# A change to a kernel

A Trainium2 kernel in Tile. Each change is traced through the code before it is run; then its result is given, and at the end why.

## The inputs

From the reference program:

~~~python
D_MODEL = 1024
BATCH = 1
SEQ = 512
DEPTH = 2
D_BRANCH = 512
D_MIX = 3 * D_BRANCH
A_HEADS = 4
A_QK_DIM = 64
A_V_DIM = 2 * A_QK_DIM
A_QK_COLS = A_HEADS * 2 * A_QK_DIM
A_V_COLS = A_HEADS * A_V_DIM
B_HEADS = 4
B_QK_DIM = 64
B_V_DIM = 128
B_QK_COLS = B_HEADS * B_QK_DIM
B_V_COLS = B_HEADS * B_V_DIM
RET_CHUNK = 128
ROPE_BASE = 10000.0
C_GROUPS = 4
C_GROUP_DIM = D_BRANCH // C_GROUPS
POOL_WINDOWS = (2, 4, 8, 16)
NUM_BUCKETS = 32
MAX_DISTANCE = 128
Q_BLOCK = 128
EPS = 1e-6
COLUMN_SIZES = (A_QK_COLS, A_QK_COLS, A_V_COLS, D_BRANCH,
                B_QK_COLS, B_QK_COLS, B_V_COLS, D_BRANCH,
                D_BRANCH, D_BRANCH)
D_IN = 2 * A_QK_COLS + A_V_COLS + 2 * B_QK_COLS + B_V_COLS + 4 * D_BRANCH
kernel_name = "hybrid_diffattn_retention_pool_encoder"
_drawn_inputs = setup_inputs
def setup_inputs(seed: int = 0) -> dict:
    key = jax.random.key(seed)
    ks = jax.random.split(key, 11)
    x = jax.random.normal(ks[0], (BATCH, SEQ, D_MODEL), jnp.float32)
    norm_w = 1.0 + 0.05 * jax.random.normal(ks[1], (DEPTH, D_MODEL), jnp.float32)
    w_in = jax.random.normal(ks[2], (DEPTH, D_MODEL, D_IN), jnp.float32) * D_MODEL ** -0.5
    diff_lambda = 0.1 * jax.random.normal(ks[3], (DEPTH, 4, A_QK_DIM), jnp.float32)
    diff_subln_w = 1.0 + 0.05 * jax.random.normal(ks[4], (DEPTH, A_V_DIM), jnp.float32)
    e = jnp.stack([5.0 + jnp.arange(B_HEADS, dtype=jnp.float32),
                   5.5 + jnp.arange(B_HEADS, dtype=jnp.float32)])
    ret_decay_logit = (jnp.log(jnp.power(2.0, e) - 1.0)[None]
                       + 0.05 * jax.random.normal(ks[5], (DEPTH, 2, B_HEADS), jnp.float32))
    pool_w = jax.random.normal(ks[6], (DEPTH, C_GROUPS, C_GROUP_DIM, C_GROUP_DIM), jnp.float32) * C_GROUP_DIM ** -0.5
    pool_scale = 0.5 + 0.1 * jax.random.normal(ks[7], (DEPTH, D_BRANCH), jnp.float32)
    w_out = jax.random.normal(ks[8], (DEPTH, D_MIX, D_MODEL), jnp.float32) * D_MIX ** -0.5
    rel_bias = 0.1 * jax.random.normal(ks[9], (NUM_BUCKETS, A_HEADS), jnp.float32)
    final_norm_w = 1.0 + 0.05 * jax.random.normal(ks[10], (D_MODEL,), jnp.float32)
    return {'x': x, 'norm_w': norm_w, 'w_in': w_in, 'diff_lambda': diff_lambda,
            'diff_subln_w': diff_subln_w, 'ret_decay_logit': ret_decay_logit,
            'pool_w': pool_w, 'pool_scale': pool_scale, 'w_out': w_out,
            'rel_bias': rel_bias, 'final_norm_w': final_norm_w}
def setup_inputs(seed=0):
    import zlib
    import numpy as np
    out = dict(_drawn_inputs(seed))
    spreads = {}
    factors = {'diff_lambda': 4.214, 'diff_subln_w': 3.336}
    for name, (base, spread) in spreads.items():
        noise = np.random.default_rng([zlib.crc32(name.encode()), seed]).standard_normal(out[name].shape)
        drawn = base * np.exp(spread * noise) if base else spread * noise
        out[name] = __import__('jax').numpy.asarray(drawn.astype(out[name].dtype))
    for name, factor in factors.items():
        out[name] = (out[name] * factor).astype(out[name].dtype)
    return out
~~~

## The kernel

This version passes the check below.

~~~python
import math
from contextlib import ExitStack
import numpy as np
import concourse.bass as bass
import concourse.tile as tile
from concourse import mybir
from concourse._compat import with_exitstack
from concourse.masks import make_identity
F32 = mybir.dt.float32
F32R = mybir.dt.float32r
AF = mybir.ActivationFunctionType
ALU = mybir.AluOpType
AX = mybir.AxisListType
P = 128
S = 512
D = 1024
KD = D // P
NT = S // P
DEPTH = 2
EPS = 1e-6
WINDOWS = (2, 4, 8, 16)
AQ, AK, AV, AG, BQ, BK, BV, BG, CU, CG = 0, 512, 1024, 1536, 2048, 2304, 2560, 3072, 3584, 4096
WBUFS = 5
PADL = 8
UW = PADL + S + 8
ORDER = "bv bqk0 bqk1 bg0 B0 cu0 cg0 bg1 B1 Cy0 cu1 cg1 bg2 B2 Cy1 cu2 cg2 bg3 B3 Cy2 cu3 cg3 qk0 av ag0 qk1 ag1 A0 Cy3 oC0 oC1 Am0 qk2 ag2 A1 Am1 qk3 ag3 A2 Am2 A3 oB0 oB1 oP0 oP1 Am3 oQ0 oQ1".split()
HIGH = {"A": 400, "Am": 400, "B": 0}
@with_exitstack
def trunk(ctx: ExitStack, tc: tile.TileContext, ins: dict, out: bass.AP):
    nc = tc.nc
    x_d = ins["x"][0]
    w_in, w_out = ins["w_in"], ins["w_out"]
    pool = ctx.enter_context(tc.tile_pool(name="sb", bufs=1))
    psum = ctx.enter_context(tc.tile_pool(name="ps", bufs=1, space=bass.MemoryType.PSUM))
    dram = ctx.enter_context(tc.tile_pool(name="dr", bufs=1, space=bass.MemoryType.DRAM))
    def sb(tag, shape, bufs=1, dt=F32, name=None):
        return pool.tile(list(shape), dt, tag=tag, bufs=bufs, name=name or tag)
    def bank(tag, bufs):
        return psum.tile([P, S], F32, tag=tag, bufs=bufs, name=tag)
    def pj():
        return bank("pj", 3)
    def lgp():
        return bank("lg", 2)
    def tpp():
        return bank("tp", 2)
    def ovp():
        return bank("ov", 1)
    def soft():
        return sb("soft", [P, S], 4)
    def ttile(shape=(P, 1024), dt=F32):
        return sb("T", shape, 4, dt)
    def mixed(tag):
        return sb(tag, [P, 2, S], 4, F32R)
    xt = [sb(f"x{t}", [P, D]) for t in range(NT)]
    def load_bcast(row):
        t = sb("wbc", [P, D])
        nc.sync.dma_start(t, row.partition_broadcast(P))
        return t
    nc.sync.dma_start(xt[0], x_d[0:P, :])
    nw = load_bcast(ins["norm_w"][0])
    ident = sb("ident", [P, P])
    make_identity(nc, ident)
    neghalf = sb("neghalf", [P, 4])
    nc.vector.memset(neghalf, -0.5)
    def g_cols(l, c):
        return [w_in[l, :, c:c + P].rearrange("(k p) c -> p k c", p=P)]
    def g_tok(l, c):
        return [w_in[l, g * 256:(g + 1) * 256, c:c + 512].rearrange("(k p) c -> p k c", p=P) for g in range(4)]
    def g_out(l, e0, half):
        return [w_out[l, e0 + g * 256:e0 + (g + 1) * 256, half * 512:(half + 1) * 512]
                .rearrange("(k p) c -> p k c", p=P) for g in range(2)]
    def unit_granules(l, u):
        if u in ("bv", "av"):
            return g_tok(l, BV if u == "bv" else AV)
        kind, i = u[:-1], int(u[-1])
        if kind in ("bg", "ag", "cu", "cg"):
            return g_cols(l, {"bg": BG, "ag": AG, "cu": CU, "cg": CG}[kind] + i * P)
        if kind == "bqk":
            return g_cols(l, BQ + i * P) + g_cols(l, BK + i * P)
        if kind == "qk":
            return g_cols(l, AQ + i * P) + g_cols(l, AK + i * P)
        if kind in ("oA", "oB", "oC"):
            return g_out(l, {"oA": 0, "oB": 512, "oC": 1024}[kind], i)
        if kind in ("oP", "oQ"):
            return g_out(l, 0, i)[0 if kind == "oP" else 1:][:1]
        return []
    granules = [g for l in range(DEPTH) for u in ORDER for g in unit_granules(l, u)]
    wt = []
    wstate = [0]
    def emit_granule():
        src = granules[len(wt)]
        shp = [P, src.shape[1], src.shape[2]]
        raw = sb("wraw", shp, 2)
        nc.sync.dma_start(raw, src)
        hi = sb("wh", shp, WBUFS, F32R)
        nc.scalar.copy(hi, raw)
        lo = sb("wl", shp, WBUFS, F32R)
        nc.vector.tensor_tensor(lo, raw, hi.bitcast(F32), op=ALU.subtract)
        wt.append((hi, lo))
    def take(n):
        i = wstate[0]
        wstate[0] += n
        while len(wt) < min(i + WBUFS, len(granules)):
            emit_granule()
        return wt[i:i + n]
    DUP = nc.gpsimd
    def split(dh, dl, src):
        nc.scalar.copy(dh, src)
        nc.vector.tensor_tensor(dl, src, dh.bitcast(F32), op=ALU.subtract)
    def rms_rows(t, wb, dst):
        st = sb("st", [P, 2], 4)
        nc.scalar.activation(dst, xt[t], AF.Square, accum_out=st[:, 0:1])
        nc.vector.tensor_scalar(st[:, 0:1], st[:, 0:1], 1.0 / D, EPS, op0=ALU.mult, op1=ALU.add)
        nc.gpsimd.tensor_tensor(st[:, 1:2], st[:, 0:1], neghalf[:, 0:1], op=ALU.pow)
        nc.vector.scalar_tensor_tensor(dst, xt[t], st[:, 1:2], wb, op0=ALU.mult, op1=ALU.mult)
    def transpose4(src, step=None):
        tp = tpp()
        for j in range(4):
            blk = src[:, j::4] if step else src[:, j * P:(j + 1) * P]
            nc.tensor.transpose(tp[:, j * P:(j + 1) * P], blk, ident)
        return tp.rearrange("p (j c) -> p j c", j=4)
    def norm_tile(t, wb, hh, hl):
        xs = ttile()
        rms_rows(t, wb, xs)
        for b in range(2):
            tv = transpose4(xs[:, b * 512:(b + 1) * 512])
            split(hh[:, b * 4:b * 4 + 4, t * P:(t + 1) * P], hl[:, b * 4:b * 4 + 4, t * P:(t + 1) * P], tv)
    def mm3(ps, lh, ll, rh, rl, first, last):
        nc.tensor.matmul(ps, lh, rh, start=first, stop=False)
        nc.tensor.matmul(ps, lh, rl, start=False, stop=False)
        nc.tensor.matmul(ps, ll, rh, start=False, stop=last)
    def mm_stacked(ps, qk, m, cols):
        nc.tensor.matmul(ps, qk[:, m, cols], qk[:, 2 + 2 * m, :], start=True, stop=False)
        nc.tensor.matmul(ps, qk[:, m, cols], qk[:, 3 + 2 * m, :], start=False, stop=True)
    def proj_tok(ps, gs, hh, hl, t):
        for k in range(KD):
            wh, wl = gs[k // 2]
            mm3(ps, hh[:, k, t * P:(t + 1) * P], hl[:, k, t * P:(t + 1) * P],
                wh[:, k % 2, :], wl[:, k % 2, :], k == 0, k == KD - 1)
    def proj_T(hh, hl):
        (wh, wl), = take(1)
        ps = pj()
        for k in range(KD):
            mm3(ps, wh[:, k, :], wl[:, k, :], hh[:, k, :], hl[:, k, :], k == 0, k == KD - 1)
        return ps
    def gate(hh, hl):
        ps = proj_T(hh, hl)
        g = sb("gate", [P, S], 2)
        nc.scalar.activation(g, ps, AF.Tanh, scale=0.5)
        nc.vector.scalar_tensor_tensor(g, g, 1.0, ps, op0=ALU.add, op1=ALU.mult)
        return g
    def stack_halves(dst, slots, src, scale, dup):
        for m in range(2):
            a, b = slice(64 * m, 64 * m + 64), slice(64 - 64 * m, P - 64 * m)
            s0 = slots + (2 * m if dup else m)
            hi = dst[a, s0, :]
            lo = dst[a, s0 + 1, :] if dup else dst[b, s0, :]
            if scale is None:
                split(hi, lo, src[a, :])
            else:
                nc.scalar.activation(hi, src[a, :], AF.Copy, scale=scale)
                nc.vector.scalar_tensor_tensor(lo, src[a, :], scale, hi.bitcast(F32), op0=ALU.mult, op1=ALU.subtract)
            if dup:
                DUP.tensor_copy(dst[b, s0:s0 + 2, :], dst[a, s0:s0 + 2, :].bitcast(F32))
    def headnorm(ov, scale, g):
        o = sb("hn", [P, S], 1)
        nc.scalar.copy(o, ov)
        og = sb("og", [P, S], 1)
        nc.vector.scalar_tensor_tensor(og, ov, scale, g, op0=ALU.mult, op1=ALU.mult)
        tv = transpose4(o, step=4)
        st = sb("st4", [P, 8], 2)
        for j in range(4):
            nc.scalar.activation(o[:, j * P:(j + 1) * P], tv[:, j, :], AF.Square, accum_out=st[:, j:j + 1])
        nc.vector.tensor_scalar(st[:, 0:4], st[:, 0:4], 1.0 / P, EPS, op0=ALU.mult, op1=ALU.add)
        nc.gpsimd.tensor_tensor(st[:, 4:8], st[:, 0:4], neghalf, op=ALU.pow)
        row = dram.tile([S], F32, tag="row", bufs=4, name="row")
        nc.sync.dma_start(row.rearrange("(p j) -> p j", j=4), st[:, 4:8])
        rb = o
        nc.sync.dma_start(rb, row.partition_broadcast(P))
        nc.vector.tensor_tensor(og, og, rb, op=ALU.mult)
        return og
    def out_half(ms, half, after=None):
        ne = len(ms)
        gs = take(ne // 2)
        for t in range(NT):
            ps = pj()
            for e in range(ne):
                wh, wl = gs[e // 2]
                mm3(ps, ms[e][:, 0, t * P:(t + 1) * P], ms[e][:, 1, t * P:(t + 1) * P],
                    wh[:, e % 2, :], wl[:, e % 2, :], e == 0, e == ne - 1)
            xs = xt[t][:, half * 512:(half + 1) * 512]
            nc.vector.tensor_tensor(xs, xs, ps, op=ALU.add)
            if after is not None:
                after(t)
    lam_t = [sb(f"lam{l}", [P, 1]) for l in range(DEPTH)]
    cols = sb("cols", [P, 10])
    gdram = dram.tile([4, 1024], F32, tag="gd", name="gd")
    ddram = dram.tile([8, 1024], F32, tag="dd", name="dd")
    edge = sb("edge", [P, 26])
    cosT = sb("cos", [P, S])
    sinT = sb("sin", [P, S])
    def small_tables():
        for q in range(4):
            nc.sync.dma_start(cosT[32 * q:32 * q + 32, :], ins["c_cos"])
            nc.sync.dma_start(sinT[32 * q:32 * q + 32, :], ins["c_sin"][q % 2])
        dec = sb("dec", [8, 16])
        z = dec[:, 0:2]
        for l in range(DEPTH):
            for d in range(2):
                nc.sync.dma_start(dec[4 * l:4 * l + 4, d:d + 1], ins["ret_decay_logit"][l, d].unsqueeze(1))
        az = dec[:, 2:4]
        nc.vector.tensor_scalar(az, z, -1.0, None, op0=ALU.mult)
        nc.vector.tensor_tensor(az, az, z, op=ALU.max)
        y = dec[:, 4:6]
        nc.scalar.activation(y, az, AF.Exp, scale=-1.0)
        s = dec[:, 6:8]
        nc.vector.tensor_scalar(s, y, 2.0, None, op0=ALU.add)
        nc.vector.reciprocal(s, s)
        nc.vector.tensor_tensor(s, s, y, op=ALU.mult)
        s2 = dec[:, 8:10]
        nc.vector.tensor_tensor(s2, s, s, op=ALU.mult)
        acc = dec[:, 10:12]
        nc.vector.memset(acc, 1.0 / 21.0)
        for k in range(9, -1, -1):
            nc.vector.tensor_tensor(acc, acc, s2, op=ALU.mult)
            nc.vector.tensor_scalar(acc, acc, 1.0 / (2 * k + 1), None, op0=ALU.add)
        nc.vector.tensor_tensor(acc, acc, s, op=ALU.mult)
        lg = dec[:, 12:14]
        nc.vector.tensor_scalar(lg, z, 0.0, None, op0=ALU.min)
        nc.vector.scalar_tensor_tensor(lg, acc, -2.0, lg, op0=ALU.mult, op1=ALU.add)
        nb = dec[:, 14:15]
        nc.vector.tensor_scalar(nb, lg[:, 1:2], -1.0, None, op0=ALU.mult)
        dist = ttile()
        nc.sync.dma_start(dist[0:8, :], ins["c_dist"].partition_broadcast(8))
        arg = ttile()
        nc.vector.tensor_scalar(arg[0:8, :], dist[0:8, :], lg[:, 0:1], None, op0=ALU.mult)
        nc.vector.scalar_tensor_tensor(arg[0:8, :], dist[0:8, :], nb, arg[0:8, :], op0=ALU.mult, op1=ALU.min)
        nc.scalar.activation(arg[0:8, :], arg[0:8, :], AF.Exp)
        nc.sync.dma_start(ddram, arg[0:8, :])
        rows = soft()
        nc.sync.dma_start(rows[0:2, 0:P], ins["diff_subln_w"])
        nc.sync.dma_start(rows[2:10, 0:P], ins["pool_scale"].rearrange("l (g c) -> (l g) c", c=P))
        tp = tpp()
        nc.tensor.transpose(tp[:, 0:10], rows[0:10, 0:P], ident[0:10, 0:10])
        for l in range(DEPTH):
            lam_init = 0.8 - 0.6 * math.exp(-0.3 * l)
            nc.vector.tensor_scalar(cols[:, l:l + 1], tp[:, l:l + 1], 0.5 * (1.0 - lam_init), None, op0=ALU.mult)
        nc.vector.tensor_scalar(cols[:, 2:10], tp[:, 2:10], 0.5, None, op0=ALU.mult)
        nc.sync.dma_start(edge, ins["c_edge"].partition_broadcast(P))
        oh = ttile()
        nc.sync.dma_start(oh[0:32, :], ins["c_onehot"])
        rb = sb("rb", [32, 4])
        nc.sync.dma_start(rb, ins["rel_bias"])
        gsb = ttile()
        for i in range(2):
            ps = lgp()
            nc.tensor.matmul(ps[0:4, :], rb, oh[0:32, i * 512:(i + 1) * 512], start=True, stop=True)
            nc.vector.tensor_copy(gsb[0:4, i * 512:(i + 1) * 512], ps[0:4, :])
        nc.sync.dma_start(gdram, gsb[0:4, :])
        dl = soft()
        nc.sync.dma_start(dl, ins["diff_lambda"].rearrange("l a d -> (l a d)").partition_broadcast(P))
        dv = dl.rearrange("p (l a b d) -> p l a b d", l=2, a=2, b=2)
        pr = soft()[:, 0:256].rearrange("p (l a d) -> p l a d", l=2, a=2)
        nc.vector.tensor_tensor(pr, dv[:, :, :, 0, :], dv[:, :, :, 1, :], op=ALU.mult)
        ls = sb("ls", [P, 4])
        nc.vector.tensor_reduce(ls, pr.rearrange("p l a d -> p (l a) d"), axis=AX.X, op=ALU.add)
        nc.scalar.activation(ls, ls, AF.Exp)
        for l in range(DEPTH):
            lam_init = 0.8 - 0.6 * math.exp(-0.3 * l)
            nc.vector.tensor_tensor(lam_t[l], ls[:, 2 * l:2 * l + 1], ls[:, 2 * l + 1:2 * l + 2], op=ALU.subtract)
            nc.vector.tensor_scalar(lam_t[l], lam_t[l], lam_init, None, op0=ALU.add)
    def toeplitz(src, row):
        t = sb("wide", [P, 896], 1)
        nc.sync.dma_start(t, bass.AP(src.tensor, src[row:row + 1, :].offset, [[1, P], [1, 896]]))
        return t
    def toep_tile(t, i):
        return t[:, i * P:i * P + S][:, ::-1]
    class Layer:
        def __init__(self, l):
            self.l = l
            self.hh, self.hl = sb("hh", [P, KD, S], 1, F32R), sb("hl", [P, KD, S], 1, F32R)
            self.gates, self.qk, self.og = {}, {}, {}
            self.mix = {"A": {}, "B": {}, "C": {}}
        def norm(self, t, wb):
            norm_tile(t, wb, self.hh, self.hl)
        def values(self):
            self.vh, self.vl = sb("vh", [P, NT, 512], 1, F32R), sb("vl", [P, NT, 512], 1, F32R)
            gs = take(4)
            for t in range(NT):
                ps = pj()
                proj_tok(ps, gs, self.hh, self.hl, t)
                split(self.vh[:, t, :], self.vl[:, t, :], ps)
        def to_mixed(self, branch, h, og):
            m = mixed("mB" if branch == "B" else "mAC")
            split(m[:, 0, :], m[:, 1, :], og)
            self.mix[branch][h] = m
        def gate(self, key):
            self.gates[key] = gate(self.hh, self.hl)
        def rotated(self):
            ps = proj_T(self.hh, self.hl)
            sw = soft()
            for q in range(4):
                a, b = 32 * q, 32 * (q ^ 1)
                nc.scalar.copy(sw[a:a + 32, :], ps[b:b + 32, :])
            r = soft()
            nc.vector.tensor_tensor(r, ps, cosT, op=ALU.mult)
            nc.vector.tensor_tensor(sw, sw, sinT, op=ALU.mult)
            nc.vector.tensor_tensor(r, r, sw, op=ALU.add)
            return r
        def b_qk(self, pr):
            t = sb("qk", [P, 6, S], 2, F32R)
            stack_halves(t, 0, self.rotated(), None, False)
            stack_halves(t, 2, self.rotated(), None, True)
            self.qk["B", pr] = t
        def b_head(self, h):
            dt_ = toeplitz(ddram, 4 * self.l + h)
            qk = self.qk["B", h // 2]
            ov = ovp()
            for m in range(NT):
                lg = lgp()
                ms = slice(m * P, (m + 1) * P)
                s0 = 2 + 2 * (h % 2)
                nc.tensor.matmul(lg, qk[:, s0, ms], qk[:, h % 2, :], start=True, stop=False)
                nc.tensor.matmul(lg, qk[:, s0 + 1, ms], qk[:, h % 2, :], start=False, stop=True)
                s = soft()
                nc.vector.scalar_tensor_tensor(s, lg, 0.125, toep_tile(dt_, m), op0=ALU.mult, op1=ALU.mult)
                it = ttile([P, 2, S], F32R)
                split(it[:, 0, :], it[:, 1, :], s)
                mm3(ov, self.vh[:, m, h * P:(h + 1) * P], self.vl[:, m, h * P:(h + 1) * P],
                    it[:, 0, :], it[:, 1, :], m == 0, m == NT - 1)
            self.to_mixed("B", h, headnorm(ov, 0.5, self.gates["bg", h]))
        def a_qk(self, h):
            t = sb("qk", [P, 6, S], 2, F32R)
            stack_halves(t, 0, proj_T(self.hh, self.hl), 0.125, False)
            stack_halves(t, 2, proj_T(self.hh, self.hl), None, True)
            self.qk["A", h] = t
        def a_head(self, h):
            qk = self.qk["A", h]
            bt = toeplitz(gdram, h)
            ov = ovp()
            for half in range(2):
                ah, al = ttile([P, NT, 256], F32R), ttile([P, NT, 256], F32R)
                for i2 in range(2):
                    i = half * 2 + i2
                    st = sb("sm", [P, 8], 4)
                    e = []
                    for mp in range(2):
                        lg = lgp()
                        mm_stacked(lg, qk, mp, slice(i * P, (i + 1) * P))
                        s = soft()
                        nc.vector.tensor_tensor_reduce(s, lg, toep_tile(bt, i), scale=1.0, scalar=-3e38,
                                                       op0=ALU.add, op1=ALU.max, accum_out=st[:, mp:mp + 1])
                        nc.vector.tensor_scalar(st[:, 2 + mp:3 + mp], st[:, mp:mp + 1], -1.0, None, op0=ALU.mult)
                        nc.scalar.activation(s, s, AF.Exp, bias=st[:, 2 + mp:3 + mp], accum_out=st[:, 4 + mp:5 + mp])
                        e.append(s)
                    nc.vector.reciprocal(st[:, 6:8], st[:, 4:6])
                    nc.vector.tensor_tensor(st[:, 7:8], st[:, 7:8], lam_t[self.l], op=ALU.mult)
                    nc.scalar.activation(e[1], e[1], AF.Copy, scale=st[:, 7:8])
                    nc.vector.scalar_tensor_tensor(e[0], e[0], st[:, 6:7], e[1], op0=ALU.mult, op1=ALU.subtract)
                    tv = transpose4(e[0])
                    split(ah[:, :, i2 * P:(i2 + 1) * P], al[:, :, i2 * P:(i2 + 1) * P], tv)
                for kt in range(NT):
                    mm3(ov[:, half * 256:(half + 1) * 256], self.vh[:, kt, h * P:(h + 1) * P],
                        self.vl[:, kt, h * P:(h + 1) * P], ah[:, kt, :], al[:, kt, :], kt == 0, kt == NT - 1)
            self.og[h] = headnorm(ov, cols[:, self.l:self.l + 1], self.gates["ag", h])
        def c_pool(self, gi):
            if gi == 0:
                pw = sb("wraw", [P, 8, P], 2)[:, 0:4, :]
                nc.sync.dma_start(pw, ins["pool_w"][self.l].rearrange("g c d -> c g d"))
                self.pwh, self.pwl = sb("pwh", [P, 4, P], 1, F32R), sb("pwl", [P, 4, P], 1, F32R)
                split(self.pwh, self.pwl, pw)
            w = WINDOWS[gi]
            hw = w // 2
            ps = proj_T(self.hh, self.hl)
            u = sb("u", [P, UW], 1)
            nc.gpsimd.memset(u[:, 0:PADL], 0.0)
            nc.gpsimd.memset(u[:, PADL + S:UW], 0.0)
            nc.scalar.copy(u[:, PADL:PADL + S], ps)
            c = sb("uc", [P, UW], 1)
            n, step, cur = UW, 1, u
            while step < w:
                n -= step
                nc.vector.tensor_tensor(c[:, 0:n], cur[:, 0:n], cur[:, step:step + n], op=ALU.add)
                cur = c
                step *= 2
            ws = c[:, PADL - hw:PADL - hw + S]
            nc.vector.tensor_tensor(ws[:, 0:hw], ws[:, 0:hw], edge[:, 2 * hw - 2 - gi:3 * hw - 2 - gi], op=ALU.mult)
            if hw > 1:
                nc.vector.tensor_tensor(ws[:, S - hw + 1:S], ws[:, S - hw + 1:S], edge[:, 3 * hw - 2 - gi:4 * hw - 3 - gi], op=ALU.mult)
            nc.vector.scalar_tensor_tensor(ws, ws, 1.0 / w, u[:, PADL:PADL + S], op0=ALU.mult, op1=ALU.subtract)
            m = mixed("mAC")
            split(m[:, 0, :], m[:, 1, :], ws)
            self.mix["C"][gi] = m
        def c_mix(self, gi):
            m = self.mix["C"][gi]
            y = pj()
            mm3(y, self.pwh[:, gi, :], self.pwl[:, gi, :], m[:, 0, :], m[:, 1, :], True, True)
            cc = 2 + 4 * self.l + gi
            g = self.gates["cg", gi]
            nc.vector.scalar_tensor_tensor(g, y, cols[:, cc:cc + 1], g, op0=ALU.mult, op1=ALU.mult)
            split(m[:, 0, :], m[:, 1, :], g)
        def run(self, u, after):
            if u in ("bv", "av"):
                self.values()
                return
            kind, i = u[:-1], int(u[-1])
            if kind in ("bg", "ag", "cg"):
                self.gate((kind, i))
            elif kind == "bqk":
                self.b_qk(i)
            elif kind == "B":
                self.b_head(i)
            elif kind == "qk":
                self.a_qk(i)
            elif kind == "A":
                self.a_head(i)
            elif kind == "Am":
                self.to_mixed("A", i, self.og[i])
            elif kind == "cu":
                self.c_pool(i)
            elif kind == "Cy":
                self.c_mix(i)
            else:
                br, es = {"oP": ("A", (0, 1)), "oQ": ("A", (2, 3))}.get(kind, (kind[1], range(4)))
                out_half([self.mix[br][e] for e in es], i, after)
    lay = Layer(0)
    for t in range(NT):
        if t > 0:
            nc.sync.dma_start(xt[t], x_d[t * P:(t + 1) * P, :])
        lay.norm(t, nw)
        emit_granule()
    for l in range(DEPTH):
        nxt = None
        for n, u in enumerate(ORDER):
            if l == 0 and n == 1:
                small_tables()
            if u == ORDER[-1]:
                if l + 1 < DEPTH:
                    nw = load_bcast(ins["norm_w"][l + 1])
                    nxt = Layer(l + 1)
                    def after(t):
                        nxt.norm(t, nw)
                else:
                    fw = load_bcast(ins["final_norm_w"])
                    def after(t):
                        y = ttile()
                        rms_rows(t, fw, y)
                        nc.sync.dma_start(out[0, t * P:(t + 1) * P, :], y)
            if u[:-1] in HIGH:
                with tc.high_priority(HIGH[u[:-1]]):
                    lay.run(u, None)
            else:
                lay.run(u, after if u == ORDER[-1] else None)
        lay = nxt
def _constants():
    lin = np.linspace(0.0, 1.0, 32, dtype=np.float32)
    theta = np.float32(1.0) / (10000.0 ** lin.astype(np.float64)).astype(np.float32)
    ang = (theta[:, None] * np.arange(S, dtype=np.float32)[None, :]).astype(np.float64)
    cos = np.cos(ang).astype(np.float32)
    sin = np.sin(ang).astype(np.float32)
    rel = 511 - np.arange(1024)
    dist = rel.astype(np.float32)
    onehot = np.zeros((32, 1024), np.float32)
    for j, r in enumerate(rel):
        n = abs(int(r))
        b = n
        if n >= 8:
            b = 8
            while b < 15 and n * n >= 64 * 2 ** (b - 7):
                b += 1
        onehot[b + (16 if r > 0 else 0), j] = 1.0
    edge = np.ones(26, np.float32)
    for gi, w in enumerate(WINDOWS):
        hw = w // 2
        o = 2 * hw - 2 - gi
        for p in range(hw):
            edge[o + p] = w / (p + hw)
        for i, p in enumerate(range(S - hw + 1, S)):
            edge[o + hw + i] = w / (S - (p - hw))
    return {
        "c_cos": cos,
        "c_sin": np.stack([-sin, sin]),
        "c_dist": dist,
        "c_onehot": onehot,
        "c_edge": edge,
    }
_INS = ["x", "norm_w", "w_in", "diff_lambda", "diff_subln_w", "ret_decay_logit", "pool_w", "pool_scale", "w_out",
        "rel_bias", "final_norm_w"]
def kernel(**inputs):
    import concourse.bacc as bacc
    from concourse.bass_utils import run_bass_kernel_spmd
    nc = bacc.Bacc("TRN2", target_bir_lowering=False, num_devices=1, dynamic_dma_scratch_size=1024)
    arrays, aps = {}, {}
    values = {n: np.ascontiguousarray(inputs[n]) for n in _INS}
    values.update(_constants())
    for name, a in values.items():
        arrays[f"in_{name}"] = a
        aps[name] = nc.dram_tensor(f"in_{name}", a.shape, mybir.dt.from_np(a.dtype), kind="ExternalInput").ap()
    o = nc.dram_tensor("out_0", (1, S, D), F32, kind="ExternalOutput").ap()
    with tile.TileContext(nc, schedule_with_timeline_sim=True) as tc:
        trunk(tc, aps, o)
    r = run_bass_kernel_spmd(nc, [arrays], core_ids=[0])
    return r.results[0]["out_0"]
~~~

## The check

Each version is built for the chip and then run in the instruction-level simulator with its race detector on. The run must end, and the outputs must be finite and agree with the reference within bounds. A version can fail by a data race, a semaphore race, a deadlock, NaN or inf, wrong values, a read of memory that it has not written, or a refusal by the build. The simulator fills memory that was never written with NaN and refuses most reads of bytes that still belong to an earlier tile. Tile gives a tile its slot at its first write; tiles of one tag take their slots in the order in which the code first writes them, while other ready work may be reordered; a deadlock over slots is found when the kernel is built.

## Change 1, to the kernel above

~~~diff
--- before.py
+++ after.py
@@ -5,7 +5,6 @@
 import concourse.tile as tile
 from concourse import mybir
 from concourse._compat import with_exitstack
-from concourse.masks import make_identity
 F32 = mybir.dt.float32
 F32R = mybir.dt.float32r
 AF = mybir.ActivationFunctionType
@@ -24,19 +23,247 @@
 PADL = 8
 UW = PADL + S + 8
 ORDER = "bv bqk0 bqk1 bg0 B0 cu0 cg0 bg1 B1 Cy0 cu1 cg1 bg2 B2 Cy1 cu2 cg2 bg3 B3 Cy2 cu3 cg3 qk0 av ag0 qk1 ag1 A0 Cy3 oC0 oC1 Am0 qk2 ag2 A1 Am1 qk3 ag3 A2 Am2 A3 oB0 oB1 oP0 oP1 Am3 oQ0 oQ1".split()
-HIGH = {"A": 400, "Am": 400, "B": 0}
+HIGH = {"A": 2000, "Am": 2000, "B": 300}
+def _axes(text):
+    out, group = [], None
+    for w in text.replace("(", " ( ").replace(")", " ) ").split():
+        if w == "(":
+            group = []
+        elif w == ")":
+            out.append(group)
+            group = None
+        elif group is not None:
+            group.append(w)
+        else:
+            out.append([w])
+    return out
+class View:
+    def __init__(self, base, p0, p1, idx, steps):
+        self.base, self.p0, self.p1, self.idx, self.steps = base, p0, p1, idx, steps
+    def __getitem__(self, key):
+        key = key if isinstance(key, tuple) else (key,)
+        a, b, _ = key[0].indices(self.p1 - self.p0)
+        return View(self.base, self.p0 + a, self.p0 + b, self.idx[key[1:]], self.steps + (("get", key),))
+    def bitcast(self, dt):
+        return View(self.base, self.p0, self.p1, self.idx, self.steps + (("bitcast", dt),))
+    def rearrange(self, pattern, **sizes):
+        if self.base.space == "dram":
+            return View(self.base, self.p0, self.p1, self.idx, self.steps + (("rearrange", pattern, sizes),))
+        lhs, rhs = (_axes(t) for t in pattern.split("->"))
+        dims = {}
+        for group, n in zip(lhs[1:], self.idx.shape):
+            known = 1
+            for g in group:
+                known *= sizes.get(g, 1)
+            for g in group:
+                dims[g] = sizes.get(g, n // known)
+        flat = [g for group in lhs[1:] for g in group]
+        want = [g for group in rhs[1:] for g in group]
+        idx = self.idx.reshape([dims[g] for g in flat]).transpose([flat.index(g) for g in want])
+        idx = idx.reshape([math.prod(dims[g] for g in group) for group in rhs[1:]])
+        return View(self.base, self.p0, self.p1, idx, self.steps + (("rearrange", pattern, sizes),))
+    def partition_broadcast(self, n):
+        return View(self.base, self.p0, self.p1, self.idx, self.steps + (("pbroadcast", n),))
+    def toeplitz(self, row):
+        return View(self.base, self.p0, self.p1, self.idx, self.steps + (("toeplitz", row),))
+    def mask(self):
+        if self.base.space == "dram":
+            return 1
+        m = np.zeros(self.base.free, np.uint8)
+        m[self.idx.reshape(-1)] = 1
+        return int.from_bytes(np.packbits(m).tobytes(), "big")
+    def resolve(self):
+        t = self.base.real
+        for step in self.steps:
+            if step[0] == "get":
+                t = t[step[1]]
+            elif step[0] == "bitcast":
+                t = t.bitcast(step[1])
+            elif step[0] == "rearrange":
+                t = t.rearrange(step[1], **step[2])
+            elif step[0] == "pbroadcast":
+                t = t.partition_broadcast(step[1])
+            else:
+                t = bass.AP(t.tensor, t[step[1]:step[1] + 1, :].offset, [[1, P], [1, 896]])
+        return t
+class Base:
+    def __init__(self, space, tag, shape, bufs, dt):
+        self.space, self.tag, self.shape, self.bufs, self.dt = space, tag, list(shape), bufs, dt
+        self.free = math.prod(shape[1:])
+        self.writes, self.reads, self.left, self.slot, self.real, self.last = [], [], 0, None, None, 0
+class Op:
+    __slots__ = ("engine", "method", "args", "kw", "deps", "users", "bases", "prio", "need", "ready", "end", "time",
+                 "kind", "hold", "unit", "nb", "start")
+LATENCY = {("PE", "PE"): 0, ("DVE", "DVE"): 60, ("ACT", "ACT"): 60, ("POOL", "POOL"): 60, ("SP", "SP"): 0}
+class Recorder:
+    def __init__(self):
+        self.ops, self.boost, self.unit = [], 0, ""
+        for name, engine in (("tensor", "PE"), ("vector", "DVE"), ("scalar", "ACT"), ("gpsimd", "POOL"), ("sync", "SP")):
+            setattr(self, name, _Engine(self, name, engine))
+    def tile(self, space, tag, shape, bufs, dt):
+        b = Base(space, tag, shape, bufs, dt)
+        return View(b, 0, shape[0], np.arange(b.free).reshape(shape[1:]), ())
+    def add(self, name, engine, method, args, kw):
+        op = Op()
+        op.engine, op.method, op.args, op.kw = engine, (name, method), args, kw
+        op.prio, op.unit = len(self.ops) - self.boost, self.unit
+        outs = [args[0]] + ([kw["accum_out"]] if "accum_out" in kw else [])
+        ins = [v for v in list(args[1:]) + [x for k, x in kw.items() if k != "accum_out"] if isinstance(v, View)]
+        deps, bases = {}, []
+        for views, write in ((ins, False), (outs, True)):
+            for v in views:
+                if not isinstance(v, View):
+                    continue
+                b, m = v.base, v.mask()
+                if b not in bases:
+                    bases.append(b)
+                def hits(entries):
+                    return [e for e in entries if e[1] < v.p1 and v.p0 < e[2] and e[3] & m]
+                for e in hits(b.writes) + (hits(b.reads) if write else []):
+                    if e[0] is not op:
+                        deps[id(e[0])] = e[0]
+                entry = (op, v.p0, v.p1, m)
+                if write:
+                    def covered(e):
+                        return v.p0 <= e[1] and e[2] <= v.p1 and not e[3] & ~m and e[0] is not op
+                    b.writes = [e for e in b.writes if not covered(e)] + [entry]
+                    b.reads = [e for e in b.reads if not covered(e)]
+                else:
+                    b.reads.append(entry)
+        for b in bases:
+            b.left += 1
+        op.bases, op.deps, op.users = bases, list(deps.values()), []
+        op.time, op.hold = cost(engine, method, args, kw)
+        self.ops.append(op)
+    def schedule(self):
+        for op in self.ops:
+            op.need, op.ready, op.end = len(op.deps), 0, None
+            for d in op.deps:
+                d.users.append(op)
+        fifo, slots = {}, {}
+        first = set()
+        for op in self.ops:
+            op.nb = 0
+            for b in op.bases:
+                if id(b) not in first:
+                    first.add(id(b))
+                    fifo.setdefault(b.tag, []).append((b, op))
+                    slots.setdefault(b.tag, [(0, i) for i in range(b.bufs)])
+                    op.nb += 1
+        heads = {t: 0 for t in fifo}
+        free = {e: 0 for e in ("PE", "DVE", "ACT", "POOL", "SP")}
+        pools = {e: [] for e in free}
+        bus, order = 0, []
+        def enable(op):
+            if op.need == 0 and op.nb == 0:
+                pools[op.engine].append(op)
+        def grant(tag):
+            q = fifo[tag]
+            while heads[tag] < len(q) and slots[tag]:
+                b, op = q[heads[tag]]
+                slots[tag].sort()
+                t, i = slots[tag].pop(0)
+                b.slot = i
+                heads[tag] += 1
+                op.ready = max(op.ready, t)
+                op.nb -= 1
+                enable(op)
+        for op in self.ops:
+            if op.need == 0 and op.nb == 0:
+                pools[op.engine].append(op)
+        for tag in fifo:
+            grant(tag)
+        while len(order) < len(self.ops):
+            best = None
+            for e, pl in pools.items():
+                if pl:
+                    t = max(free[e], min(op.ready for op in pl))
+                    if best is None or t < best[0]:
+                        best = (t, e)
+            assert best is not None, "the order of the units leaves every engine waiting"
+            t, e = best
+            pl = pools[e]
+            op = min((o for o in pl if o.ready <= t + SLACK[e]), key=lambda o: o.prio)
+            pl.remove(op)
+            start = max(t, op.ready)
+            op.start = start
+            free[e] = start + op.hold
+            if e == "SP":
+                bus = max(bus, start + 1500) + op.time
+                op.end = bus + 900
+            else:
+                op.end = start + op.time
+            order.append(op)
+            for b in op.bases:
+                b.left -= 1
+                b.last = max(b.last, op.end + 60)
+                if b.left == 0:
+                    slots[b.tag].append((b.last, b.slot))
+                    grant(b.tag)
+            for u in op.users:
+                u.need -= 1
+                u.ready = max(u.ready, op.end + LATENCY.get((op.engine, u.engine), 250 if "PE" in (op.engine, u.engine) else 130))
+                enable(u)
+        self.span = max(op.end for op in order)
+        return order
+class _Engine:
+    def __init__(self, rec, name, engine):
+        self._rec, self._name, self._engine = rec, name, engine
+    def __getattr__(self, method):
+        return lambda *args, **kw: self._rec.add(self._name, self._engine, method, args, kw)
+SLACK = {"PE": 40, "DVE": 40, "ACT": 40, "POOL": 0, "SP": 0}
+def cost(engine, method, args, kw):
+    out = args[0]
+    n = out.idx.size if isinstance(out, View) else 0
+    psum = any(isinstance(a, View) and a.base.space == "psum" for a in args)
+    if engine == "PE":
+        if method == "transpose":
+            return 109, 109
+        f32 = args[1].base.dt == F32 and not any(s[0] == "bitcast" for s in args[1].steps)
+        if f32:
+            return 2 * 110 + 4 * n * 0.417, 2 * 110 + 4 * n * 0.417
+        t = max(107, n * 0.417) + 2.5
+        return t, t
+    if engine == "SP":
+        nbytes = (out.p1 - out.p0) * n * 4 if isinstance(out, View) and out.base.space != "dram" else P * D * 4
+        if isinstance(out, View) and out.base.space == "dram":
+            nbytes = 16384
+        return nbytes / 360.0, 460
+    if engine == "DVE":
+        if method == "tensor_tensor":
+            t = 1.041 * n + 69
+        elif method == "scalar_tensor_tensor":
+            t = 1.041 * n + 127
+        elif method == "tensor_scalar":
+            t = (1.17 if psum else 0.64) * n + 69
+        elif method == "tensor_copy":
+            t = (1.04 if psum else 0.521) * n + 68
+        elif method == "reciprocal":
+            t = 6.2 * n + 69
+        else:
+            t = 1.041 * max(n, 2) + 75
+        return t, t
+    if engine == "ACT":
+        t = 0.833 * n + (52 if psum else 94)
+        for k in ("bias", "scale"):
+            t += 93 * isinstance(kw.get(k), View)
+        t += 93 * ("accum_out" in kw)
+        return t, t
+    if method == "tensor_tensor":
+        return 300 + 164 * n, 300 + 164 * n
+    return 60 + 1.3 * n, 60 + 1.3 * n
 @with_exitstack
 def trunk(ctx: ExitStack, tc: tile.TileContext, ins: dict, out: bass.AP):
-    nc = tc.nc
+    nc = Recorder()
     x_d = ins["x"][0]
     w_in, w_out = ins["w_in"], ins["w_out"]
     pool = ctx.enter_context(tc.tile_pool(name="sb", bufs=1))
     psum = ctx.enter_context(tc.tile_pool(name="ps", bufs=1, space=bass.MemoryType.PSUM))
     dram = ctx.enter_context(tc.tile_pool(name="dr", bufs=1, space=bass.MemoryType.DRAM))
     def sb(tag, shape, bufs=1, dt=F32, name=None):
-        return pool.tile(list(shape), dt, tag=tag, bufs=bufs, name=name or tag)
+        return nc.tile("sb", tag, shape, bufs, dt)
     def bank(tag, bufs):
-        return psum.tile([P, S], F32, tag=tag, bufs=bufs, name=tag)
+        return nc.tile("psum", tag, [P, S], bufs, F32)
     def pj():
         return bank("pj", 3)
     def lgp():
@@ -59,7 +286,7 @@
     nc.sync.dma_start(xt[0], x_d[0:P, :])
     nw = load_bcast(ins["norm_w"][0])
     ident = sb("ident", [P, P])
-    make_identity(nc, ident)
+    nc.sync.dma_start(ident, ins["c_ident"])
     neghalf = sb("neghalf", [P, 4])
     nc.vector.memset(neghalf, -0.5)
     def g_cols(l, c):
@@ -103,7 +330,7 @@
         while len(wt) < min(i + WBUFS, len(granules)):
             emit_granule()
         return wt[i:i + n]
-    DUP = nc.gpsimd
+    DUP = nc.vector
     def split(dh, dl, src):
         nc.scalar.copy(dh, src)
         nc.vector.tensor_tensor(dl, src, dh.bitcast(F32), op=ALU.subtract)
@@ -173,7 +400,7 @@
             nc.scalar.activation(o[:, j * P:(j + 1) * P], tv[:, j, :], AF.Square, accum_out=st[:, j:j + 1])
         nc.vector.tensor_scalar(st[:, 0:4], st[:, 0:4], 1.0 / P, EPS, op0=ALU.mult, op1=ALU.add)
         nc.gpsimd.tensor_tensor(st[:, 4:8], st[:, 0:4], neghalf, op=ALU.pow)
-        row = dram.tile([S], F32, tag="row", bufs=4, name="row")
+        row = nc.tile("dram", "row", [S], 4, F32)
         nc.sync.dma_start(row.rearrange("(p j) -> p j", j=4), st[:, 4:8])
         rb = o
         nc.sync.dma_start(rb, row.partition_broadcast(P))
@@ -194,8 +421,8 @@
                 after(t)
     lam_t = [sb(f"lam{l}", [P, 1]) for l in range(DEPTH)]
     cols = sb("cols", [P, 10])
-    gdram = dram.tile([4, 1024], F32, tag="gd", name="gd")
-    ddram = dram.tile([8, 1024], F32, tag="dd", name="dd")
+    gdram = nc.tile("dram", "gd", [4, 1024], 1, F32)
+    ddram = nc.tile("dram", "dd", [8, 1024], 1, F32)
     edge = sb("edge", [P, 26])
     cosT = sb("cos", [P, S])
     sinT = sb("sin", [P, S])
@@ -271,7 +498,7 @@
             nc.vector.tensor_scalar(lam_t[l], lam_t[l], lam_init, None, op0=ALU.add)
     def toeplitz(src, row):
         t = sb("wide", [P, 896], 1)
-        nc.sync.dma_start(t, bass.AP(src.tensor, src[row:row + 1, :].offset, [[1, P], [1, 896]]))
+        nc.sync.dma_start(t, src.toeplitz(row))
         return t
     def toep_tile(t, i):
         return t[:, i * P:i * P + S][:, ::-1]
@@ -446,12 +673,21 @@
                         y = ttile()
                         rms_rows(t, fw, y)
                         nc.sync.dma_start(out[0, t * P:(t + 1) * P, :], y)
-            if u[:-1] in HIGH:
-                with tc.high_priority(HIGH[u[:-1]]):
-                    lay.run(u, None)
-            else:
-                lay.run(u, after if u == ORDER[-1] else None)
+            nc.boost, nc.unit = HIGH.get(u[:-1], 0), u
+            lay.run(u, after if u == ORDER[-1] else None)
+            nc.boost = 0
         lay = nxt
+    pools = {"sb": pool, "psum": psum, "dram": dram}
+    with tc.manual_schedule():
+        for op in nc.schedule():
+            for b in op.bases:
+                if b.real is None:
+                    name = f"{b.tag}_{b.slot}"
+                    b.real = pools[b.space].tile(b.shape, b.dt, tag=name, bufs=1, name=name)
+            def real(v):
+                return v.resolve() if isinstance(v, View) else v
+            name, method = op.method
+            getattr(getattr(tc.nc, name), method)(*[real(a) for a in op.args], **{k: real(v) for k, v in op.kw.items()})
 def _constants():
     lin = np.linspace(0.0, 1.0, 32, dtype=np.float32)
     theta = np.float32(1.0) / (10000.0 ** lin.astype(np.float64)).astype(np.float32)
@@ -478,6 +714,7 @@
         for i, p in enumerate(range(S - hw + 1, S)):
             edge[o + hw + i] = w / (S - (p - hw))
     return {
+        "c_ident": np.eye(P, dtype=np.float32),
         "c_cos": cos,
         "c_sin": np.stack([-sin, sin]),
         "c_dist": dist,
@@ -497,7 +734,7 @@
         arrays[f"in_{name}"] = a
         aps[name] = nc.dram_tensor(f"in_{name}", a.shape, mybir.dt.from_np(a.dtype), kind="ExternalInput").ap()
     o = nc.dram_tensor("out_0", (1, S, D), F32, kind="ExternalOutput").ap()
-    with tile.TileContext(nc, schedule_with_timeline_sim=True) as tc:
+    with tile.TileContext(nc) as tc:
         trunk(tc, aps, o)
     r = run_bass_kernel_spmd(nc, [arrays], core_ids=[0])
     return r.results[0]["out_0"]
~~~

### Trace

1. The hunks, in order.
- The `make_identity` import goes.
- `HIGH` becomes 2000/2000/300; `View`, `Base`, `Recorder` and `cost` are added: dependency tracking, a slot queue per tag, a list scheduler.
- `nc` is a `Recorder`; `sb` and `bank` return Views.
- `ident` [128,128] comes by DMA from `c_ident`.
- `DUP` moves from GpSimd to VectorE (tag `qk`, partitions 0:64 and 64:128).
- `row`, `gdram`, `ddram` become recorded DRAM tiles; `toeplitz` is deferred.
- `tc.high_priority` gives way to `nc.boost`; ops are emitted under `tc.manual_schedule()`, one tag `f"{b.tag}_{b.slot}"` per slot, `bufs=1`.
- `c_ident` joins the constants; `schedule_with_timeline_sim` goes.

2. Do Views reproduce every indexing form? `xt[t][:, 512:1024]` gives `idx[512:1024]`. `src[:, j::4]` and `[:, ::-1]` are plain numpy slices; partition steps never occur. `dst[a, s0, :]` gives `idx[s0, :]`, 512 entries. `dl.rearrange("p (l a b d) -> ...", l=2, a=2, b=2)`: known = 8, d = 512//8 = 64. `pr.rearrange("p l a d -> p (l a) d")` gives dims 2,2,64 and shape [4,64]. `tp.rearrange(j=4)` gives c = 128. `bitcast` goes between two 4-byte types, so the mask is unchanged. `resolve` replays the same steps on the real tile.

3. DRAM tiles. `row` has shape `[S]`: `free = math.prod([]) = 1`, `np.arange(1).reshape([])` is legal, and `rearrange` and `mask` return early for `dram`. The write and the broadcast read both span 0..512 with mask 1, so the read depends on the write. `gdram` and `ddram` are written whole once; `toeplitz(row)` keeps p0..p1 and so depends on that write. Row 7 of `ddram`: offset 7168, largest element 7168+127+895 = 8190 < 8192.

4. Are dependencies complete? `outs` holds `args[0]` and `accum_out`; `ins` holds the other args and View keywords, among them `bias=st[:, 2+mp:3+mp]` and `scale=st[:, 7:8]`. Matmul accumulation is recorded as repeated writes, so each matmul onto `ps` depends on the one before. `covered` drops only entries inside the new write, and each of them is also a hit, so order survives through the chain. In `headnorm`: `o` written by `nc.scalar.copy`, read by four transposes, overwritten by four Squares (each column block meets every `j::4` mask), overwritten by the DMA into `rb`, read by the final `tensor_tensor`. Every link is a hit. The emitted order is therefore a topological order of the original data flow.

5. Accumulation groups within a bank. The Trainium skill, "PSUM — Partial Sum Buffer", states that a first matmul clears the written-bits of the whole bank on its quadrants, so two open groups that both begin with `start=True` in one bank and quadrant cannot both keep their sums. Only `ov` in `a_head` holds two groups: columns 0:256 and 256:512, whose masks do not meet, so the recorder has no edge between them. Can half 1's `start=True` come before half 0's twelve matmuls end? Half 1's first matmul needs `ah` of half 1, at the end of two further softmax tiles. Those share `lg` (2 slots), `soft` (4) and `tp` (2), granted first in, first out. `ah` of half 1 at i=2 needs the third `tp` tile, which waits for a release of i=0's or i=1's `tp`; at i=3 it needs the fourth, which waits for one more release of an earlier `tp`. So i=3's split likely follows a full transposition after i=1's transposes. Half 0's matmuls are ready once i=1's splits end and carry lower `prio` than every half-1 PE op, and the pick is `min(..., key=prio)` among ready ops with PE-to-PE latency 0. Each chained matmul is ready the moment its predecessor ends, so the chain of twelve is never overtaken by a later op of the same unit. This closes by priority rather than by an edge; the simulated schedule is deterministic.

6. Slot reuse. `b.left` counts ops touching a base; the slot returns only when it is 0, after that op is appended to `order`. The next base's first op enters a pool only through `grant`, so it is emitted after all accessors of the previous one. Tile then sees a new tile of tag e.g. `soft_2`, `bufs=1`, first written after the last use of the former. `hh` of layer 1: its first write in `after(0)` follows the last `proj_T` (`ag3`) of layer 0. `wbc`: the next norm weight waits for four `rms_rows` reads.

7. Double enabling? `enable` fires from `grant` when `nb` reaches 0 and from the users loop when `need` reaches 0. In one step `grant` runs first while `need` is still 1, then the users loop appends once. An initial op with `nb > 0` is added by `grant` alone. No duplicates.

8. The assertion on a stuck schedule. Slots are granted in order of first touch, the rule that Tile applied to the passing version with equal `bufs`. Weights: `take(4)` at i=0 has granules 0..3 already emitted and adds granule 4, five live for `WBUFS` 5. Then `take(1)` at i=4 emits 5..8, each reusing a slot of 0..3, whose readers were all recorded in `values`. At the end `min(i+5, len(granules))` stops. `T` in `a_head`: two tiles per half, four slots. `mB`: four tiles live until `oB1`, four slots. Most grants wait only on earlier-recorded ops, so a feasible order is likely; an eager grant still respects the queue order.

9. Space. PSUM: `pj` 3, `lg` 2, `tp` 2, `ov` 1 = 8 banks, one tag each. SBUF: each slot tag is sized to its largest tile, at most the former shared maximum (`T` 4096 bytes, `wraw` 4096 bytes), so the total does not grow.

10. New instructions. `ident`: written by one HWDGE DMA, fp32 to fp32, before the first transpose through the recorded edge. `DUP.tensor_copy(dst[b, s0:s0+2, :], dst[a, ...].bitcast(F32))` on VectorE: one SBUF input of 64 partitions from 0, output from 64, and the reverse for m=1; both start on quadrant edges. The Trainium skill, "VectorE: DVE Perf Modes", ties the hang to two SBUF inputs in different quadrants and the overlap fault to shared bytes; here there is one input and disjoint partitions. The neighbour `scalar_tensor_tensor(lo, src[a,:], ..., hi)` with `lo` on `b` has inputs on the same partitions `a`. The output is F32R from VectorE, the same form as `dl` in `split`. The copy depends on both `hi` and `lo` through partition and mask hits.

11. Removed waits. No semaphore is written by hand; Tile generates them. The body of `tc.manual_schedule()` is not printed, so its treatment of releases is not traced. With emission in dependency order, in-order queues cannot form a cycle. ScalarE and VectorE reading one PSUM bank in `split` stay chained through `hi`; other same-bank pairs of two engines within a tile are serialised by Tile.

12. Weighing. No printed line yields a certain fault. The riskiest access is the second group in `ov`, closed by `min(..., key=lambda o: o.prio)`; next comes slot reuse, closed by `if b.left == 0`. The remaining exposure is a build refusal or race in unprinted builder code. The forecast is a pass.

Verdict before the run: it passes the check (chance of passing: 66 in 100).

### Result

The version deadlocked.

~~~text
DeadlockException: Deadlock detected!
Tile u_0_74 (needed by I-75, InstMemset from kernel.py::690) is waiting for a slot of tag 'u_0' (without tag= or offset=, a tile's tag is its name) of pool 'sb' (bufs=1); all of that tag's slots are held by u_0_67.
Tile T_0_144 (needed by I-145, InstDMACopy from kernel.py::690) is waiting for a slot of tag 'T_0' (without tag= or offset=, a tile's tag is its name) of pool 'sb' (bufs=1); all of that tag's slots are held by T_0_104.
If the tiles on a line above must be live at the same time, raise bufs= for their tag or give some of them another tag.
  line 737, in kernel: with tile.TileContext(nc) as tc:
~~~

## Trying a fix

`u_0_74` waits at memset I-75 while `u_0_67` holds the only slot of `u_0`. In `schedule`, only the first recorded op of a base counts in `nb`. In `c_pool` that is the memset of `u[:, 0:PADL]`; the memset of `u[:, PADL + S:UW]` meets no recorded columns, so it has no dependency and no grant to await. Later heads' tail memsets thus enter the GpSimd list at once, before the first `u` is finished. Step 6 missed this. I-145 waiting for `T_0`, held by `T_0_104`, is likely a consequence: `rms_rows` needs `pow` on GpSimd too. Disjoint writes of `tp`, `sm`, `qk`, `hh` and `vh` share the slip. Every later op on a base must follow its first one; `Recorder.add` supplies that for all tags, where chaining the memsets mends only `u`.

~~~diff
--- before.py
+++ after.py
@@ -132,4 +132,8 @@
                     b.reads.append(entry)
         for b in bases:
+            if b.left == 0:
+                b.first = op
+            else:
+                deps[id(b.first)] = b.first
             b.left += 1
         op.bases, op.deps, op.users = bases, list(deps.values()), []
~~~

Every op on a base now follows the op that holds its grant, and a grant follows the last access to the previous tile of that slot, so emission no longer opens `u_0` or any other slot early. The new edges point to earlier recorded ops and make no cycle; no tile or byte is added. The order changes widely, so a fault behind the deadlock, in the builder's handling of the manual order or in PSUM sharing, may still show. A pass is more likely. Chance of passing: 77 in 100.

The patched version stopped with an error in the simulator.

~~~text
RuntimeError: I-1632: start=True matmul into ov_0_1573 clears the has_written bits of its PSUM bank on partitions 0-127 while an accumulation group is still open there (no stop=True yet): that group's next start=False matmul would overwrite its partial sums instead of accumulating
~~~

### A second try, on top of the first

The first fault is gone: no deadlock is reported, and one that it hid now shows. I-1632 is a `start=True` matmul into `ov_0_1573` while another group is open in that bank. Only `a_head` puts two groups in one `ov` tile, columns 0:256 and 256:512. Their masks do not meet, so `add` gives the second group no edge to the first one's end. Step 5 relied on priority, but priority ranks ready ops only. Each `kt` also needs `vh[:, kt, :]` and `vl`; with `A` boosted by 2000 and `av` not, half 0 can likely wait for a later `kt` while half 1, needing only `kt == 0`, is ready. A repair must order each `start=True` after all earlier recorded writes of its bank; `add` does this for every tile.

~~~diff
--- before.py
+++ after.py
@@ -137,4 +137,8 @@
                 deps[id(b.first)] = b.first
             b.left += 1
+        if kw.get("start"):
+            for e in args[0].base.writes:
+                if e[0] is not op:
+                    deps[id(e[0])] = e[0]
         op.bases, op.deps, op.users = bases, list(deps.values()), []
         op.time, op.hold = cost(engine, method, args, kw)
~~~

Half 0's twelve matmuls are a chain, and the last one stays in `writes` when half 1 starts, so the new edge puts the whole first group, with its `stop=True`, before the second. The other `start=True` matmuls are first writes of their tiles and gain nothing. Edges point to earlier ops only, so no cycle arises and no space is added. A further hidden fault in values or a race remains possible, but a pass is more likely. Chance of passing: 84 in 100.

The patched version passed the check.

The first patched run confirms that the first-op edge removes the deadlock; the second, with both edges, passes in the simulator, not on a chip. That half 0 waited for a later `kt` is inferred: no message names it. Both faults are cured. The first edge orders more than it needs to: in the recorder's schedule every op on a tile follows the tile's first op, where its grant would do. As far as the written-bits alone go, the second try's "must order" is too strong: half 1's first matmul could instead go without `start=True`, since half 0's first one clears the bank's written-bits and, by the first edge, comes before it; the simulator's check on open groups is not traced for that form. "Later heads' tail memsets" are those of later pool groups.

## Why change 1 failed

A slot grant must hold back every op on a tile, but `op.nb += 1` counts under `if id(b) not in first`. Under `tc.manual_schedule()` GpSimd keeps the emitted order, so a `pow` behind a blocked memset cannot run. In the original kernel Tile ordered these writes itself. Second rule: an open accumulation group must end before another `start=True` reaches its PSUM bank and quadrants; in the original kernel, queue order sufficed.

On a chip. The build stops while the instructions are being ordered, so no program exists and nothing reaches a chip.

The trace in hindsight. Step 6 went wrong: "Tile then sees a new tile of tag e.g. `soft_2`, `bufs=1`, first written after the last use of the former." The sentence before it holds for the first recorded op; this one assumes that every later op on the tile depends on that op. Step 7 read the opening loop for duplicates only; listing ops with `need == 0 and nb == 0` would have shown the second `u` memset of every group.

Step 5 named the missing edge between the `ov` groups and then closed it by priority. "Half 0's matmuls are ready once i=1's splits end" leaves out `vh` and `vl`, which `values` writes tile by tile at a lower priority, into tags with one slot whose earlier tiles the `B` heads read. For the same reason "Each chained matmul is ready the moment its predecessor ends" is false. The run of the first patch showed the groups interleaved, and the patched version orders them by an edge.

Step 11's "in-order queues cannot form a cycle" is false, since slot waits are edges that the emitted order ignored. Step 8's feasibility concerns the recorder's assertion only. Step 12 repeats the errors of steps 5 and 6: both faults lay in the printed recorder and scheduler, not in unprinted builder code.

To carry over. When a change adds its own scheduler with slot reuse, check that every op on a tile, not only the first recorded, is held until the slot is granted. List the writes to disjoint parts of a tile that no recorded edge ties to its first op, and see where they land in their engine's queue. Where two accumulation groups that both begin with `start=True` share a PSUM bank and quadrant, ask what orders the second after the end of the first: a priority ranks only ops that are ready.
